# A change to a kernel

A Trainium2 kernel in raw Bass. Each change is traced through the code before it is run; then its result is given, and at the end why.

## The inputs

From the reference program:

~~~python
D_MODEL = 1024
BATCH = 1
SEQ = 256
DEPTH = 2
D_FF = 2816
CHUNK = 128
A_GROUPS = 8
A_GROUP_DIM = 128
A_WIDTH = A_GROUPS * A_GROUP_DIM
B_HEAD_DIM = 64
B_WIDTH = D_MODEL
B_HEADS = B_WIDTH // B_HEAD_DIM
DECAY_LORA = 64
AAA_LORA = 64
MV_LORA = 32
GATE_WIDTH = 2 * D_MODEL
SHIFT_WIDTH_FIRST = 3 * B_WIDTH + DECAY_LORA + AAA_LORA
SHIFT_WIDTH_REST = SHIFT_WIDTH_FIRST + MV_LORA
IN_WIDTH_FIRST = GATE_WIDTH + 2 * A_WIDTH + SHIFT_WIDTH_FIRST
IN_WIDTH_REST = GATE_WIDTH + 2 * A_WIDTH + SHIFT_WIDTH_REST
NORM_EPS = 1e-6
LN_EPS = 1e-5
GN_EPS = 64e-5
_first_inputs = first_inputs
_narrow_inputs = first_inputs
N_MIXERS = 2
HEAD_DIM = 64
FOX_HEADS = D_MODEL // HEAD_DIM
DIL_HEADS = D_MODEL // HEAD_DIM
DIL_CONFIGS = ((128, 1), (512, 4), (2048, 16))
N_DIL_GROUPS = len(DIL_CONFIGS)
ROPE_THETA = 500000.0
ROPE_DIM = HEAD_DIM // 4
Q_BLOCK = 128
EPS = 1e-6
MACARON_WEIGHT = 0.5
N_SUBLAYERS = 3
N_FOX_LAYERS = (DEPTH + 1) // 2
N_DIL_LAYERS = DEPTH // 2
def setup_inputs(seed=0):
    out = dict(first_inputs(seed))
    for name, value in second_inputs(seed + 1).items():
        if name != "x":
            out[name + "_2"] = value
    return out
def setup_inputs(seed=0):
    import zlib
    import numpy as np
    out = dict(_drawn_inputs(seed))
    spreads = {}
    factors = {'mod_b_2': 8.0,
     'norm_g_2': 8.0,
     'fox_b_f_2': 2.909,
     'fox_q_g_2': 8.0,
     'fox_k_g_2': 8.0,
     'dil_q_g_2': 8.0,
     'dil_k_g_2': 8.0}
    for name, (base, spread) in spreads.items():
        noise = np.random.default_rng([zlib.crc32(name.encode()), seed]).standard_normal(out[name].shape)
        drawn = base * np.exp(spread * noise) if base else spread * noise
        out[name] = __import__('jax').numpy.asarray(drawn.astype(out[name].dtype))
    for name, factor in factors.items():
        out[name] = (out[name] * factor).astype(out[name].dtype)
    return out
~~~

## The kernel

This version passes the check below. Parts that the changes do not touch are left out, as marked.

~~~python
import numpy as np
import concourse.bass as bass
from concourse import mybir
F32 = mybir.dt.float32
F32R = mybir.dt.float32r
I32 = mybir.dt.int32
I8 = mybir.dt.int8
ALU = mybir.AluOpType
ACT = mybir.ActivationFunctionType
AX = mybir.AxisListType
P = 128
T = 256
D = 1024
DT = D // P
FF = 2816
FT = FF // P
# ... lines 17 to 30 left out
SUB = CH // 2
# ... lines 32 to 87 left out
def attention_steps(l):
    at = {}
    def after(half, step, n):
        at.setdefault(half, []).append((step, n))
# ... lines 92 to 134 left out
    for half in range(max(at) + 1):
        if half < halves:
            steps.append(("half", half))
        elif half < halves + 4:
            steps.append(("fill", half - halves))
        steps += sorted(at.get(half, []), key=lambda step: order.index(step[0]))
# ... lines 141 to 154 left out
class Plan:
    def __init__(self):
        self.uses = {}
        self.filled = {}
        self.emptied = {"act": 0, "dve": 0}
# ... lines 160 to 165 left out
    def use(self, key, engine, at_once=True):
        self.uses[key] = (len(self.order), engine)
        self.order.append(key)
        if at_once:
            self.fill(key)
            self.empty(key)
    def empty(self, key):
        engine = self.uses[key][1]
        self.emptied[engine] += 1
        self.uses[key] += (self.emptied[engine],)
# ... lines 176 to 189 left out
def make_plan():
    p = Plan()
    def ffn(i):
        p.stream(("ffn", i), FFN_UNITS)
        for j in range(FT):
            p.use(("gu", i, j), "dve")
            if i < MOD_NETWORKS and mod_done(j) is not None:
                MOD_AT["ffn", i, mod_done(j)] = len(MOD_AT)
        for d in range(DT // 2):
            p.use(("down", i, d), "dve")
            if i < MOD_NETWORKS:
                MOD_AT["ffn", i, MOD_FFN + d] = len(MOD_AT)
    for l in range(2):
        ffn(2 * l)
        p.stream(("mix", l), 37)
        for s in range(13):
            p.use(("shift", l, s), "dve" if s < EARLY_UNITS else "act")
        for s in range(4):
            p.use(("z", l, s), "dve")
        for s in range(4):
            p.use(("a", l, s), "act")
        if l:
            for s in range(4):
                p.use(("vr", l, s), "act")
        p.use(("kksum", l), "dve", at_once=False)
        for s in range(4):
            p.use(("va", l, s), "act")
# ... lines 217 to 219 left out
            if s >= 2:
                for n in (2 * s - 4, 2 * s - 3):
                    p.use(("kkb", l, n), "dve")
        for s in range(4):
            p.use(("u", l, s), "act")
            if s == 1:
                for n in range(2):
                    p.use(("wsum", l, n), "dve")
            if s >= 2:
                for n in (2 * s - 4, 2 * s - 3):
                    p.use(("bonus", l, n), "dve")
        for s in range(4):
            p.use(("vt", l, s), "act")
        p.use(("cum", l, 0), "act")
        for c, i, a, b in SOLVE:
# ... lines 235 to 240 left out
            if a == "st":
                p.use(("y", l, c), "act", at_once=False)
# ... lines 243 to 245 left out
            if b == "score0":
                p.use(("kbt", l, c + 1), "act")
            if b and b[:5] == "score":
                for hh in range(2):
                    p.use(("score", l, c + 1, 2 * int(b[5]) + hh), "dve")
            stage, s = group_norm_at(c, i)
            if stage in ("mean", "var"):
                p.use(("g" + stage, l, s), "dve")
            if c < 0 and i == SGU_STEP:
                for n in range(4):
                    p.use(("sgu", l, n), "dve")
            if b and i == GATE_STEPS[0]:
                p.use(("gate", l, c + 1), "act", at_once=False)
            if b and i == GATE_STEPS[-1]:
                p.fill(("gate", l, c + 1))
            if c == DT - 1:
                for n, steps in enumerate(PA_STEPS):
                    if i == steps[0]:
                        p.use(("pa", l, n), "dve", at_once=False)
                    if i == steps[-1]:
                        p.fill(("pa", l, n))
            if i == CUM_STEP and c + 2 < DT:
                p.use(("cum", l, c + 2), "act")
        p.empty(("pa", l, 1))
        p.use(("gmean", l, 3), "dve")
        p.use(("pa", l, 2), "dve", at_once=False)
        p.fill(("pa", l, 2))
# ... lines 273 to 283 stand in the diff
        ffn(2 * l + 1)
    for l in range(2):
        ffn(4 + 2 * l)
        p.stream(("mix", 2 + l), (13, 36)[l])
        for step, n in ATTENTION[l]:
            if step == "half" and n % 2 == 0:
                p.use(("tile", l, n // 2), "dve" if TILES[l][n // 2][0] == "f" else "act", at_once=False)
            elif step == "half":
                p.fill(("tile", l, n // 2))
            elif step == "copy" and TILES[l][n][0] != "f":
                p.empty(("tile", l, n))
            elif step == "gate":
                p.empty(("tile", 0, 0))
            elif step == "decay":
                p.use(("decay", 0), "dve")
        p.stream(("out", 2 + l), 4)
        for d in range(4):
            p.use(("out", 2 + l, d), "dve")
        ffn(5 + 2 * l)
    for i in range(MOD_NETWORKS):
        done = 0
# ... lines 305 to 326 left out
def build_program(nc, src, out):
# ... lines 328 to 345 left out
    v_first = place("v_first", [P, DT, T])
# ... lines 347 to 380 left out
    bonus = v_first
# ... lines 382 to 406 left out
    yb_hi = over("yb_hi", [P, DT, T], 8, F32R)
    yb_lo = over("yb_lo", [P, DT, T], 0, F32R)
# ... lines 409 to 442 left out
    sv = nc.alloc_psum_tensor("solve_banks", [P, 5, 512], F32)
# ... lines 444 to 463 left out
    halves_used = signal("halves_used")
    lin_filled = signal("lin_filled")
    emptied = {"act": signal("emptied_by_act"), "dve": signal("emptied_by_dve")}
# ... lines 467 to 516 left out
    yb_ready = signal("yb_ready")
# ... lines 518 to 544 left out
    def add_piece(last_of=None):
# ... lines 546 to 550 left out
        else:
            piece_free.append((lin_filled, PLAN.filled[last_of]))
# ... lines 553 to 555 left out
    def add_half(last_of=None):
        if last_of is None:
            used_halves[0] += 1
            half_free.append((halves_used, used_halves[0]))
        else:
            half_free.append((lin_filled, PLAN.filled[last_of]))
# ... lines 562 to 570 left out
    for l in range(2):
# ... lines 572 to 575 left out
        add_units((k, l, s) for k in ("pa", "pb") for s in range(4))
# ... lines 577 to 604 left out
    def wait_filled(eng, key):
        eng.wait_ge(lin_filled, PLAN.filled[key])
        return lin[:, PLAN.uses[key][0] % 3, :]
    def wait_emptied(eng, key):
        _, engine, count = PLAN.uses[key]
        eng.wait_ge(emptied[engine], count)
    def pairs(bank):
        return bank.rearrange("p (a t) -> p a t", a=2)
# ... lines 613 to 663 left out
    with nc.Block() as block:
# ... lines 665 to 738 left out
        def _(act):
# ... lines 740 to 745 left out
            def keep_ahead(w, ahead=AHEAD):
                while next_half[0] <= min(w + ahead, HALVES - 1):
                    n = next_half[0]
                    item = PLAN.item_of["unit", n // 2]
                    act.wait_ge(raw_loaded[item % RAW_SLOTS], 16 * (item // RAW_SLOTS + 1))
                    if n >= SPLIT_SLOTS:
                        act.wait_ge(*half_free[n - SPLIT_SLOTS])
                    nc.scalar.activation(split[:, n % SPLIT_SLOTS, 0, :],
                                         raw[:, item % RAW_SLOTS, (n % 2) * HALF * P:(n % 2 + 1) * HALF * P],
                                         ACT.Copy).then_inc(hi_ready, 1)
                    next_half[0] += 1
# ... lines 757 to 789 left out
            def rough_high(n, i):
                x_wait(act, n, i)
                if n >= 7 and i == 0:
                    act.wait_ge(gains_ready, n - 6)
                    nc.scalar.activation(rough[:, 0, :, T:T + 2], shift_row(n), ACT.Copy)
                for c in (2 * i, 2 * i + 1):
                    ins = nc.scalar.activation(rough[:, 0, c, 0:T], x[:, c, :], ACT.Copy, scale=gain_of(n, c))
                ins.then_inc(rough_hi, 1)
            def split_h(n):
                m = n if n < 6 else n - 1
                for s, tiles in enumerate(NORM_STEPS):
# ... lines 801 to 803 left out
                    c = tiles[0]
                    if n < 6:
                        nc.scalar.activation(h[:, 0, c:c + len(tiles), :],
                                             pieces[:, c // 2 % 2, c % 2:c % 2 + len(tiles), :], ACT.Copy)\
                            .then_inc(h_hi_ready, 1)
                    else:
                        for c in tiles:
# ... lines 811 to 813 left out
            def ffn(i):
                base = FFN_AT[i]
                norm(ffn_norm(i))
                for j in range(FT):
# ... lines 818 to 825 left out
                    if not early:
                        wait_filled(act, ("gu", i, j))
                        nc.scalar.activation(units[:, n % 3, :, :], unit_banks(i, j)[:, :, T:2 * T], ACT.Copy)\
# ... lines 829 to 841 left out
            def hidden_high(i, j):
                n = FT * i + j
                gated(act, i, j)
                nc.scalar.activation(hidden[:, 0, j, :], product[:, n % 3, :], ACT.Copy).then_inc(hidden_hi, 1)
            def rwkv(l):
                base = MIX_AT[l]
                norm(3 * l + 1)
                for s in range(13):
                    keep_ahead(base + 2 * s + 1)
                    n = 13 * l + s
                    if s >= EARLY_UNITS:
                        bank = wait_filled(act, ("shift", l, s))
                        act.wait_ge(mixed, n - 1)
                        nc.scalar.activation(raw_shift[:, n % 2, :, 1:T + 1], pairs(bank), ACT.Copy)\
                            .then_inc(emptied["act"], 1)
# ... lines 857 to 866 left out
                for s in range(4):
# ... lines 868 to 871 left out
                    ins.then_inc(emptied["act"], 1)
                if l:
                    for s in range(4):
# ... lines 875 to 880 left out
                        ins.then_inc(emptied["act"], 1)
                key_square(l, 2)
                key_square(l, 3)
                for s in range(4):
# ... lines 885 to 892 left out
                    ins.then_inc(emptied["act"], 1)
                for s in range(4):
# ... lines 895 to 910 left out
                    nc.scalar.activation(u_[:, 2 * s:2 * s + 2, :], pairs(bank), ACT.Gelu_apprx_tanh)\
                        .then_inc(emptied["act"], 1)
                wait_emptied(act, ("bonus", l, 3))
                for s in range(4):
                    bank = wait_filled(act, ("vt", l, s))
                    nc.scalar.activation(v_[:, 2 * s:2 * s + 2, :], pairs(bank), ACT.Copy)\
                        .then_inc(emptied["act"], 1)
                gates = base + 2 * 21
                proj = gates + 2 * DT
                solve("cum", l, 0)
                for c, i, a, b in SOLVE:
                    if b and i == GATE_TAKEN:
                        bank = wait_filled(act, ("gate", l, c + 1))
                        act.wait_ge(scaled, DT * l + c + 2)
                        nc.scalar.activation(gate_sig[:, :, c + 1, :], pairs(bank), ACT.Sigmoid)\
                            .then_inc(emptied["act"], 1)
                    if a:
                        solve(a, l, c)
                    if b:
                        solve(b, l, c + 1)
                    stage, s = group_norm_at(c, i)
                    if stage:
                        group_norm(stage, l, s)
                    if c < 0 and i == SGU_HIGH:
                        act.wait_ge(ya_temp, 4 * l + 4)
                        for n in range(4):
                            nc.scalar.activation(ya_hi[:, 2 * n:2 * n + 2, :], u_[:, 2 * n:2 * n + 2, :], ACT.Copy)\
                                .then_inc(ya_hi_ready, 1)
                    if b and i in SPLIT_STEPS:
                        keep_ahead(gates + 2 * (c + 1) + 1, 1 + SPLIT_STEPS.index(i))
                    if c == DT - 1 and i in PA_SPLITS:
                        keep_ahead(proj + PA_SPLITS[i], 0)
                    if i == CUM_STEP and c + 2 < DT:
                        solve("cum", l, c + 2)
                group_norm("square", l, 3)
                keep_ahead(proj + 4)
# ... lines 947 to 964 stand in the diff
            def key_square(l, s):
                act.wait_ge(kk_scaled, 4 * l + s + 1)
                square(("kk", l, s), kk[:, 2 * s:2 * s + 2, :])
            def group_norm(stage, l, s):
                w = slice(2 * s, 2 * s + 2)
                if stage == "square":
                    wait_emptied(act, ("gmean", l, s))
                    nc.scalar.activation(k_[:, w, :], r_[:, w, :], ACT.Square).then_inc(group_squared, 1)
                elif stage == "root":
                    root(k_[:, w, :], k_[:, w, :])
                elif stage == "high":
                    act.wait_ge(yb_temp, 4 * l + s + 1)
                    nc.scalar.activation(yb_hi[:, w, :], r_[:, w, :], ACT.Copy).then_inc(yb_hi_ready, 1)
            def solve(stage, l, c):
                q, b = DT * l + c, c % 2
                n = q // 2
                z_bank, zlast_bank = (bank.rearrange("p (a t) -> p a t", a=4) for bank in
                                      (sv[:, 2 * b, 4 * SUB:8 * SUB], sv[:, 2 * b + 1, 0:4 * SUB]))
                if stage == "cum":
                    bank = wait_filled(act, ("cum", l, c))
                    cum = bank[:, 0:NCH * (CH + 1)].rearrange("p (j t) -> p j t", j=NCH)
# ... lines 986 to 988 left out
                    nc.scalar.activation(e_neg[:], cum, ACT.Exp, scale=-1.0).then_inc(emptied["act"], 1)
                elif stage == "score0":
                    bank = wait_filled(act, ("kbt", l, c))
                    nc.scalar.activation(kbt[:, b, :, :], bank[:, 0:2 * P].rearrange("p (a t) -> p a t", a=2),
                                         ACT.Copy).then_inc(emptied["act"], 1)
                elif stage == "zlast":
                    act.wait_ge(z_done[b], 6 * n + 6)
                    nc.scalar.activation(z_[0:SUB, b, :, :], zlast_bank[0:SUB], ACT.Copy).then_inc(z_ready[b], 1)
                    act.wait_ge(t_ready[b], 6 * n + 6)
                    nc.scalar.activation(q_full[SUB:CH, b, :, 0:SUB], tq[SUB:CH, b, 1, :, :], ACT.Copy)
                    for hh in range(2):
                        ins = nc.scalar.activation(q_full[0:SUB, b, 2 * hh:2 * hh + 2, SUB:CH],
                                                   tq[0:SUB, b, 1, 2 * (1 - hh):2 * (2 - hh), :], ACT.Copy)
                    ins.then_inc(q_copied[b], 1)
                elif stage[0] == "z":
                    act.wait_ge(z_done[b], 6 * n + int(stage[1]) + 1)
                    nc.scalar.activation(z_[:, b, :, :], z_bank, ACT.Copy).then_inc(z_ready[b], 1)
                elif stage == "y":
                    bank = wait_filled(act, ("y", l, c))
                    nc.scalar.activation(r_[:, c, :], bank[:, 0:T], ACT.Copy).then_inc(emptied["act"], 1)
            def attention(l):
# ... lines 1010 to 1016 left out
                for step, n in ATTENTION[l]:
                    if step == "half":
# ... lines 1019 to 1034 left out
                    elif step == "turn":
# ... lines 1036 to 1039 left out
                        for i in range(2):
                            gain = col("fox_g", i) if l == 0 else col("dil_g", 2 * g + i)
                            ins = nc.scalar.activation(qk[:, s % 2, g, i, :, :], sv[:, 2 + i, :], ACT.Copy, scale=gain)
# ... lines 1043 to 1053 left out
                    elif step == "probs":
# ... lines 1055 to 1059 left out
                        nc.scalar.activation(pt[:, n % 2, :, 0:w], sv[:, 2:4, 0:w], ACT.Copy).then_inc(turn_read, 1)
                    elif step == "o":
                        act.wait_ge(values_done, TASKS * l + 2 * n + 2)
                        nc.scalar.activation(o_hi[:, n, :], o_bank, ACT.Copy).then_inc(o_hi_ready, 1)
# ... lines 1064 to 1066 left out
            def copy_tile(l, n):
# ... lines 1068 to 1071 left out
                if kind == "v":
                    if s >= 2:
                        act.wait_ge(values_done, TASKS * l + 4 * (s - 1))
                    nc.scalar.activation(vtok[:, s % 2, g, :, :], bank, ACT.Copy).then_inc(emptied["act"], 1)
# ... lines 1076 to 1082 left out
                nc.scalar.activation(qk_tok[:, m % 2, i, :], bank, ACT.Copy).then_inc(emptied["act"], 1)
# ... lines 1084 to 1100 left out
        def _(dve):
# ... lines 1102 to 1108 left out
            def keep_ahead(w, ahead=AHEAD):
                while next_half[0] <= min(w + ahead, HALVES - 1):
                    n = next_half[0]
                    item = PLAN.item_of["unit", n // 2]
                    dve.wait_ge(hi_ready, n + 1)
                    V.tensor_tensor(split[:, n % SPLIT_SLOTS, 1, :],
                                    raw[:, item % RAW_SLOTS, (n % 2) * HALF * P:(n % 2 + 1) * HALF * P],
                                    split[:, n % SPLIT_SLOTS, 0, :].bitcast(F32), ALU.subtract).then_inc(lo_ready, 1)
                    next_half[0] += 1
# ... lines 1118 to 1133 left out
            def norm(n):
# ... lines 1135 to 1151 left out
                for s, tiles in enumerate(NORM_STEPS):
# ... lines 1153 to 1167 left out
                    c = tiles[0]
                    if n < 6:
                        V.tensor_tensor(h[:, 1, c:c + len(tiles), :],
                                        pieces[:, c // 2 % 2, c % 2:c % 2 + len(tiles), :],
                                        h[:, 0, c:c + len(tiles), :].bitcast(F32), ALU.subtract).then_inc(h_ready, 1)
                    else:
                        for c in tiles:
# ... lines 1175 to 1202 left out
            def ffn(i):
                base = FFN_AT[i]
                norm(ffn_norm(i))
                for j in range(FT):
# ... lines 1207 to 1213 left out
                    elif not early:
                        dve.wait_ge(rest_copied, LATE.index((i, j)) + 1)
                        V.tensor_tensor(units[:, n % 3, :, :], unit_banks(i, j)[:, :, 0:T], units[:, n % 3, :, :],
                                        ALU.add)\
                            .then_inc(emptied["dve"], 1)
# ... lines 1219 to 1242 left out
            def first_unit(i, j):
                wait_filled(dve, ("gu", i, j))
                banks, n = unit_banks(i, j), FT * i + j
                if ffn_norm(i) >= 7:
                    V.tensor_copy(unit_bias[:, n % 3, :].unsqueeze(2), banks[:, :, T:T + 1])
                V.tensor_tensor(units[:, n % 3, :, :], banks[:, :, 0:T], wide(rstd[:], 2), ALU.mult)\
                    .then_inc(emptied["dve"], 1)
                wait_emptied(dve, ("gu", i, j))
            def residual(key, c, factor, which):
                bank = pairs(wait_filled(dve, key))
                if key[0] == "down":
# ... lines 1254 to 1265 left out
                    ins.then_inc(emptied["dve"], 1)
                elif factor is not None:
                    V.scalar_tensor_tensor(x[:, c:c + 2, :], bank, factor, x[:, c:c + 2, :], ALU.mult, ALU.add)\
                        .then_inc(emptied["dve"], 1)
                else:
# ... lines 1271 to 1275 left out
                    ins.then_inc(emptied["dve"], 1)
            def rwkv(l):
# ... lines 1278 to 1280 left out
                for s in range(13):
                    keep_ahead(base + 2 * s + 1)
                    n = 13 * l + s
                    if s < EARLY_UNITS:
                        bank = wait_filled(dve, ("shift", l, s))
                        V.tensor_tensor(raw_shift[:, n % 2, :, 1:T + 1], pairs(bank), wide(rstd[:], 2), ALU.mult)\
                            .then_inc(emptied["dve"], 1)
# ... lines 1288 to 1309 left out
                for s in range(4):
                    bank = wait_filled(dve, ("z", l, s))
                    V.tensor_tensor(decay[:, s // 2, (s % 2) * 512:(s % 2 + 1) * 512], bank,
                                    w0_b[:, (s % 2) * 512:(s % 2 + 1) * 512], ALU.add).then_inc(emptied["dve"], 1)
                if l:
                    for s in range(4):
                        wait_emptied(dve, ("vr", l, s))
                        vs = v_[:, 2 * s:2 * s + 2, :]
                        link(V.tensor_tensor(diff[:], v_first[:, 2 * s:2 * s + 2, :], vs, ALU.subtract))
# ... lines 1319 to 1326 left out
                V.tensor_scalar(kkn[:], bank[0:HEADS, 0:T], 1e-24, None, ALU.max).then_inc(emptied["dve"], 1)
# ... lines 1328 to 1352 left out
                for n in range(2):
                    bank = wait_filled(dve, ("wsum", l, n))
                    for g in range(4 * n, 4 * n + 4):
                        t = slice(g * CH, (g + 1) * CH)
                        ins = V.scalar_tensor_tensor(bs_b[:, t], bank[:, (g % 4) * CH:(g % 4 + 1) * CH],
                                                     ln_b1024[:, g:g + 1], bs_b[:, t], ALU.mult, ALU.add)
                    ins.then_inc(emptied["dve"], 1)
# ... lines 1360 to 1369 left out
                proj = gates + 2 * DT
                solve("cum_a", l, 0)
                solve("cum_b", l, 0)
                for c, i, a, b in SOLVE:
# ... lines 1374 to 1377 left out
                    stage, s = group_norm_at(c, i)
                    if stage:
                        group_norm(stage, l, s)
                    if i in CUM_PARTS and c + 2 < DT:
                        solve(CUM_PARTS[i], l, c + 2)
                    if c < 0:
                        spatial(i, l)
                    if c == DT - 1 and i in PA_SPLITS:
                        keep_ahead(proj + PA_SPLITS[i], 0)
                    if c == DT - 1 and i == PA_TAKEN:
                        first_product(l, 0)
                    if c == DT - 1 and i in MOD_DOTS:
                        mod_dot(MOD_AT["solve", l], MOD_DOTS[i])
                    if b and i in SPLIT_STEPS:
                        keep_ahead(gates + 2 * (c + 1) + 1, 1 + SPLIT_STEPS.index(i))
                first_product(l, 1)
                group_norm("mean", l, 3)
                keep_ahead(proj + 4)
                for stage in ("var", "invert0", "invert1", "invert2", "invert3"):
                    group_norm(stage, l, 3)
                first_product(l, 2)
# ... lines 1399 to 1405 stand in the diff
                    keep_ahead(proj + 8 + 2 * s + 1)
                    w = slice(2 * s, 2 * s + 2)
                    bank = wait_filled(dve, ("pb", l, s))
                    V.tensor_tensor(diff[:], pairs(bank), gate_sig[:, 1, w, :], ALU.mult).then_inc(emptied["dve"], 1)
                    wait_emptied(dve, ("pb", l, s))
                    V.tensor_tensor(merged[:, w, :], merged[:, w, :], diff[:], ALU.add).then_inc(merged_ready, 1)
                    dve.wait_ge(merged_hi, 4 * l + s + 1)
                    V.tensor_tensor(h[:, 1, w, :], merged[:, w, :], h[:, 0, w, :].bitcast(F32), ALU.subtract)\
                        .then_inc(merged_split, 1)
                for d in range(4):
                    keep_ahead(OUT_AT[l] + 2 * d + 1)
                    early_rest(("out", l), d)
                    residual(("out", l, d), 2 * d, 1.0, None)
            def first_product(l, s):
                w = slice(2 * s, 2 * s + 2)
                bank = wait_filled(dve, ("pa", l, s))
                wait_emptied(dve, ("gate", l, DT - 1))
                V.tensor_tensor(merged[:, w, :], pairs(bank), gate_sig[:, 0, w, :], ALU.mult)\
                    .then_inc(emptied["dve"], 1)
            def group_norm(stage, l, s):
                w = slice(2 * s, 2 * s + 2)
                o = k_[:, w, :]
                if stage == "mean":
                    wait_emptied(dve, ("y", l, 2 * s + 1))
                    bank = wait_filled(dve, ("gmean", l, s))
                    V.scalar_tensor_tensor(r_[:, w, :], pairs(bank), -1.0 / HD, r_[:, w, :], ALU.mult, ALU.add)\
                        .then_inc(emptied["dve"], 1)
                elif stage == "var":
                    bank = wait_filled(dve, ("gvar", l, s))
                    V.tensor_scalar(o, pairs(bank), 1.0 / HD, GN_EPS, ALU.mult, ALU.add).then_inc(emptied["dve"], 1)
# ... lines 1436 to 1453 left out
                elif stage == "rest":
                    dve.wait_ge(yb_hi_ready, 4 * l + s + 1)
                    V.tensor_tensor(yb_lo[:, w, :], r_[:, w, :], yb_hi[:, w, :].bitcast(F32), ALU.subtract)\
                        .then_inc(yb_ready, 1)
            def unit_keys(l, s):
                w = slice(2 * s, 2 * s + 2)
                bank = wait_filled(dve, ("kkb", l, s))
                V.tensor_tensor(kk[:, w, :], kk[:, w, :], pairs(bank), ALU.mult).then_inc(emptied["dve"], 1)
# ... lines 1462 to 1468 left out
            def spatial(i, l):
                if i == SGU_STEP:
                    for s in range(4):
# ... lines 1472 to 1477 left out
                        ins.then_inc(emptied["dve"], 1)
# ... lines 1479 to 1494 left out
            def spatial_rest(l, s):
                w = slice(2 * s, 2 * s + 2)
# ... lines 1497 to 1499 left out
            def bonus_of(l, s):
                bank = wait_filled(dve, ("bonus", l, s))
                w = slice(2 * s, 2 * s + 2)
                V.tensor_tensor(bonus[:, w, :], pairs(bank), v_[:, w, :], ALU.mult).then_inc(emptied["dve"], 1)
            def solve(stage, l, c):
# ... lines 1505 to 1509 left out
                if stage == "cum_a":
# ... lines 1511 to 1513 left out
                    for sub in range(2):
                        t = slice(SUB * sub, SUB * (sub + 1))
# ... lines 1516 to 1524 left out
                elif stage[:5] == "score":
                    j = int(stage[5])
                    for hh in range(2):
                        bank = wait_filled(dve, ("score", l, c, 2 * j + hh))
                        V.tensor_tensor(gbk[b][:, 2 * hh + j, :].rearrange("p (a t) -> p a t", a=2),
                                        bank.rearrange("p (a t) -> p a t", a=2), wide(mask, 2), ALU.mult)\
                            .then_inc(emptied["dve"], 1)
# ... lines 1532 to 1534 left out
                elif stage == "seed":
                    dve.wait_ge(cleared[b], n + 1)
                    dve.wait_ge(p_done[b], 7 * n + 1)
                    for straight in range(2):
                        for h_ in range(2):
                            a = slice(2 * (h_ ^ 1 ^ straight), 2 * (h_ ^ 1 ^ straight) + 2)
# ... lines 1541 to 1554 left out
                elif stage == "st":
                    dve.wait_ge(rec_pe, 5 * q + 3)
                    for hh in range(2):
                        w = slice(64 * hh, 64 * hh + 64)
# ... lines 1559 to 1567 left out
            def attention(l):
# ... lines 1569 to 1599 left out
                for step, n in ATTENTION[l]:
                    if step == "half":
# ... lines 1602 to 1604 left out
                    elif step == "gate":
                        bank = wait_filled(dve, ("tile", 0, 0))[:, 0:NCH * HEADS].rearrange("p (j n) -> p j n", j=NCH)
                        V.tensor_tensor(ls[:], bank, wide(bf_b[:], NCH), ALU.add).then_inc(emptied["dve"], 1)
# ... lines 1608 to 1616 left out
                    elif step == "decay":
                        bank = wait_filled(dve, ("decay", 0))
                        V.tensor_copy(decays[:], bank[:, 0:T]).then_inc(emptied["dve"], 1)
# ... lines 1620 to 1703 left out
        def _(pe):
            M = nc.tensor.matmul
            def bank_for(key):
                n = PLAN.uses[key][0]
                if n >= 3:
                    wait_emptied(pe, PLAN.order[n - 3])
                return lin[:, n % 3, :]
            def half_ready(w):
                pe.wait_ge(lo_ready, w + 1)
                return split[:, w % SPLIT_SLOTS, :, :]
            def three(o, w_hi, w_lo, a_hi, a_lo, start, stop, skip=False):
                M(o, w_hi, a_hi, start=start, stop=False, skip_group_check=skip)
                M(o, w_hi, a_lo, start=False, stop=False, skip_group_check=skip)
                return M(o, w_lo, a_hi, start=False, stop=stop, skip_group_check=skip)
            def two_tiles(w, key, acts, ready=None):
                bank = bank_for(key)
                if ready is not None:
                    halves = [half_ready(w), half_ready(w + 1)]
                    for k in range(DT):
                        ready(k)
                        for i in range(2):
                            s = halves[i]
                            hi, lo = acts[i]
                            t = slice(k * P, (k + 1) * P)
                            ins = three(bank[:, i * T:(i + 1) * T], s[:, 0, t], s[:, 1, t], hi[:, k, :], lo[:, k, :],
                                        k == 0 and i == 0, k == DT - 1 and i == 1, skip=True)
                            if k == DT - 1:
                                ins.then_inc(halves_used if i == 0 else lin_filled, 1)
                    return
                for i in range(2):
                    s = half_ready(w + i)
                    hi, lo = acts[i]
                    for k in range(DT):
                        t = slice(k * P, (k + 1) * P)
                        ins = three(bank[:, i * T:(i + 1) * T], s[:, 0, t], s[:, 1, t], hi[:, k, :], lo[:, k, :],
                                    k == 0, k == DT - 1)
                    if i == 0:
                        ins.then_inc(halves_used, 1)
                ins.then_inc(lin_filled, 1)
            HH = (h[:, 0, :, :], h[:, 1, :, :])
            def tokens_major(w, key, width):
                bank = bank_for(key)
                for i in range(2):
                    s = half_ready(w + i)
                    for j in range(NCH):
                        o = bank[:, j * width:(j + 1) * width]
                        for k in range(4):
                            m = slice(k * 2 * P, k * 2 * P + width)
# ... lines 1752 to 1758 left out
                    if i == 0:
                        ins.then_inc(halves_used, 1)
                ins.then_inc(lin_filled, 1)
            def first_tiles(w, key, n, j):
                halves = [half_ready(w), half_ready(w + 1)]
# ... lines 1764 to 1767 left out
                else:
                    bank = bank_for(key)
# ... lines 1770 to 1773 left out
                for i, k in order:
# ... lines 1775 to 1782 left out
                    t, m = slice(k * P, (k + 1) * P), o.shape[-1]
                    ins = three(o, s[:, 0, t], s[:, 1, t], rough[:, 0, k, 0:m], rough[:, 1, k, 0:m],
                                k == 0 and (own or i == 0), k == DT - 1 and (own or i == 1), skip=True)
                    if k == DT - 1:
                        ins.then_inc(halves_used if i == 0 else lin_filled, 1)
# ... lines 1788 to 1792 left out
            def unit_tiles(w, i, j, ready):
                unit_free(i, j)
                banks = unit_banks(i, j)
                order = [(e, k) for k in range(DT) for e in range(2)] if ready else \
                    [(e, k) for e in range(2) for k in range(DT)]
                halves = [half_ready(w), half_ready(w + 1)] if ready else []
                for e, k in order:
                    if ready and e == 0:
                        ready(k)
                    if not ready and k == 0:
                        halves.append(half_ready(w + e))
                    s, t = halves[e], slice(k * P, (k + 1) * P)
                    M(pairs(banks[:, e, :]), s[:, 0, t], h[:, :, k, :], start=k == 0, stop=False)
                    ins = M(banks[:, e, 0:T], s[:, 1, t], h[:, 0, k, :], start=False, stop=k == DT - 1)
                    if k == DT - 1:
                        ins.then_inc(halves_used if e == 0 else lin_filled, 1)
# ... lines 1809 to 1826 left out
            def ffn(i):
# ... lines 1828 to 1837 left out
                for d in range(4):
# ... lines 1839 to 1842 left out
                    for e in range(2):
                        bank = down_banks(d)[:, e, :]
                        for k in range(FT):
                            flat = (2 * d + e) * FT + k
                            w = base + flat // HALF
                            if flat % HALF == 0:
                                half_ready(w)
# ... lines 1850 to 1852 left out
                            t = slice(flat % HALF * P, (flat % HALF + 1) * P)
                            M(pairs(bank), s[:, 0, t], hidden[:, :, k, :], start=k == 0, stop=False)
                            ins = M(bank[:, 0:T], s[:, 1, t], hidden[:, 0, k, :], start=False, stop=k == FT - 1)
                            last = e == 1 and k == FT - 1
                            if last:
                                ins.then_inc(lin_filled, 1)
                            elif flat % HALF == HALF - 1:
                                ins.then_inc(halves_used, 1)
                    early_sums(("down", i), d)
            def transposes(key, t):
                bank = bank_for(key)
# ... lines 1864 to 1867 left out
                ins.then_inc(lin_filled, 1)
            def rwkv(l):
# ... lines 1870 to 1879 left out
                for s in range(4):
                    bank = bank_for(("z", l, s))
                    j = s // 2
                    M(bank, lora[0:64, 0, j * CH:(j + 1) * CH], w2a2[0:64, (s % 2) * 512:(s % 2 + 1) * 512],
                      start=True, stop=True).then_inc(lin_filled, 1)
                for s in range(4):
                    bank = bank_for(("a", l, s))
# ... lines 1887 to 1890 left out
                    ins.then_inc(lin_filled, 1)
                if l:
                    for s in range(4):
                        bank = bank_for(("vr", l, s))
# ... lines 1895 to 1898 left out
                        ins.then_inc(lin_filled, 1)
                bank = bank_for(("kksum", l))
                key_sums(l, bank, (0, 1))
                for s in range(4):
# ... lines 1903 to 1905 left out
                    if s >= 2:
                        pe.wait_ge(kk_rooted, l + 1)
                        for n in (2 * s - 4, 2 * s - 3):
                            bank = bank_for(("kkb", l, n))
# ... lines 1910 to 1915 left out
                            ins.then_inc(lin_filled, 1)
                for s in range(4):
                    two_tiles(base + 2 * (17 + s), ("u", l, s), (HH, HH))
                    if s == 1:
                        pe.wait_ge(zeroed, l + 1)
                        for n in range(2):
                            bank = bank_for(("wsum", l, n))
                            M(bank, mean_w, ws_t[:, 4 * n:4 * n + 4, :], start=True, stop=True).then_inc(lin_filled, 1)
                    if s >= 2:
                        for n in (2 * s - 4, 2 * s - 3):
                            bank = bank_for(("bonus", l, n))
                            pe.wait_ge(rk_ready, 4 * l + n + 1)
                            M(bank, head_w, bonus[:, 2 * n:2 * n + 2, :], start=True, stop=True)\
                                .then_inc(lin_filled, 1)
# ... lines 1930 to 1934 left out
                proj = gates + 2 * DT
                YA, YB = (ya_hi, ya_lo), (yb_hi, yb_lo)
                solve("cum", l, 0)
                for c, i, a, b in SOLVE:
                    if c == DT - 1 and i == 0:
                        pe.wait_ge(ya_ready, 4 * l + 4)
                    if a:
                        solve(a, l, c)
                    if b:
                        solve(b, l, c + 1)
                    stage, s = group_norm_at(c, i)
                    if stage:
                        group_norm(stage, l, s)
                    if c < 0 and i == SGU_STEP:
                        spatial(l)
                    if b and i in GATE_STEPS:
                        part_products(("gate", l, c + 1), gates + 2 * (c + 1), HH, i, GATE_STEPS)
                    if c == DT - 1:
                        for n, steps in enumerate(PA_STEPS):
                            if i in steps:
                                part_products(("pa", l, n), proj + 2 * n, YA, i, steps)
                    if i == CUM_STEP and c + 2 < DT:
                        solve("cum", l, c + 2)
                group_norm("mean", l, 3)
# ... lines 1959 to 1970 stand in the diff
                              (lambda k: pe.wait_ge(merged_split, 4 * l + k // 2 + 1)) if d == 0 else None)
                    early_sums(("out", l), d)
            def part_products(key, w, acts, i, steps):
                n = i - steps[0]
                first, last = TPU * n // len(steps), TPU * (n + 1) // len(steps)
                bank = bank_for(key) if first == 0 else lin[:, PLAN.uses[key][0] % 3, :]
                hi, lo = acts
                for f in range(first, last):
                    i, k = divmod(f, DT)
                    s = half_ready(w + i)
                    t = slice(k * P, (k + 1) * P)
                    ins = three(bank[:, i * T:(i + 1) * T], s[:, 0, t], s[:, 1, t], hi[:, k, :], lo[:, k, :],
                                k == 0, k == DT - 1)
                    if f == DT - 1:
                        ins.then_inc(halves_used, 1)
                if last == TPU:
                    ins.then_inc(lin_filled, 1)
            def key_sums(l, bank, pairs_):
                for s in pairs_:
                    p = PIECE["kk", l, s]
                    pe.wait_ge(squared, p + 1)
# ... lines 1992 to 1995 left out
                    ins.then_inc(piece_used if s < 3 else lin_filled, 1)
            def spatial(l):
                pe.wait_ge(va_ready, l + 1)
                for s in range(4):
                    bank = bank_for(("sgu", l, s))
# ... lines 2001 to 2004 left out
                    ins.then_inc(lin_filled, 1)
            def group_norm(stage, l, s):
                w = slice(2 * s, 2 * s + 2)
                if stage == "mean":
                    bank = bank_for(("gmean", l, s))
                    wait_emptied(pe, ("y", l, 2 * s + 1))
                    M(bank, head_w, r_[:, w, :], start=True, stop=True).then_inc(lin_filled, 1)
                elif stage == "var":
                    bank = bank_for(("gvar", l, s))
                    pe.wait_ge(group_squared, 4 * l + s + 1)
                    M(bank, head_w, k_[:, w, :], start=True, stop=True).then_inc(lin_filled, 1)
            def solve(stage, l, c):
                q, b = DT * l + c, c % 2
                n = q // 2
                zb, pb, b4 = sv[:, 2 * b, :], sv[:, 2 * b + 1, :], sv[:, 4, :]
                part = lambda i: slice(i * CH, (i + 1) * CH)
                rbt, akt, rkt = (lambda i, a=a: gbk[b][:, i, part(a)] for a in (1, 2, 3))
                half = lambda i: slice(SUB * i, SUB * (i + 1))
# ... lines 2023 to 2025 left out
                if stage == "cum":
                    bank = bank_for(("cum", l, c))
# ... lines 2028 to 2030 left out
                    ins.then_inc(lin_filled, 1)
                elif stage[:5] == "score":
                    j = int(stage[5])
                    if j == 0:
                        pe.wait_ge(scaled, q + 1)
                        bank = bank_for(("kbt", l, c))
                        for a, t in enumerate((kappa, beta)):
                            ins = nc.tensor.transpose(bank[:, part(a)], t[:, 0, :], ident)
                        ins.then_inc(lin_filled, 1)
                    banks = [bank_for(("score", l, c, 2 * j + hh)) for hh in range(2)]
                    for a, t in enumerate((beta, kappa)):
                        for hh in range(2):
                            w = half(hh)
                            ins = M(banks[hh][:, 2 * a * CH:2 * (a + 1) * CH], t[w, j, :], ar[w, c % 3, j, :],
                                    start=True, stop=True)
                            if a:
                                ins.then_inc(lin_filled, 1)
                elif stage == "seed":
                    if n:
                        pe.wait_ge(q_final[b], n)
                    for j in range(NCH):
                        for sub in range(2):
                            for hh in range(2):
                                w, i = half(hh), 2 * hh + j
                                al, be = ar[w, c % 3, j, half(1 - sub)], beta[w, j, half(sub)]
                                a = slot(i, sub)
                                M(sv[half(sub), 2 * b + (hh == sub), half(a)], al, be, start=True, stop=True)
                                ins = M(sv[half(1 - sub), 2 * b + (hh != sub), half(4 + a)], be, al,
                                        start=True, stop=True)
                    ins.then_inc(p_done[b], 1)
                elif stage == "zlast":
                    pe.wait_ge(t_ready[b], 6 * n + 6)
                    w = half(0)
                    for i in range(4):
                        ins = M(pb[w, half(i)], gbk[b][w, i, half(0)], tq[w, b, 0, i, :], start=True, stop=True)
                    ins.then_inc(z_done[b], 1)
                elif stage == "plast":
                    pe.wait_ge(z_ready[b], 6 * n + 6)
                    w = half(0)
                    for i in range(4):
                        ins = M(zb[half(1), half(i)], z_[w, b, i, :], tq[w, b, 1, slot(i, 1), :], start=True, stop=True)
                    ins.then_inc(p_done[b], 1)
                elif stage[0] == "z":
                    pe.wait_ge(t_ready[b], 6 * n + int(stage[1]) + 1)
                    for i, sub in blocks:
                        w, a = half(sub), slot(i, sub)
                        ins = M(zb[half(1 - sub), half(4 + a)], gbk[b][w, i, half(1 - sub)], tq[w, b, 0, a, :],
                                start=True, stop=True)
                    ins.then_inc(z_done[b], 1)
                elif stage[0] == "p":
                    pe.wait_ge(z_ready[b], 6 * n + int(stage[1]) + 1)
                    for i, sub in blocks:
                        w, a = half(1 - sub), slot(i, sub)
                        z, qt = z_[w, b, a, :], tq[w, b, 1, a, :]
                        M(zb[half(sub), half(a)], qt, z, start=True, stop=True)
                        ins = M(pb[w, half(a)], z, qt, start=True, stop=True)
# ... lines 2087 to 2099 left out
                elif stage == "st":
# ... lines 2101 to 2103 left out
                    y = bank_for(("y", l, c))
                    for hh in range(2):
                        w = slice(64 * hh, 64 * hh + 64)
# ... lines 2107 to 2121 left out
                elif stage == "y":
# ... lines 2123 to 2125 left out
                    for hh in range(2):
                        w = slice(64 * hh, 64 * hh + 64)
# ... lines 2128 to 2131 left out
                    ins.then_inc(lin_filled, 1)
            def attention(l):
# ... lines 2134 to 2136 left out
                for step, n in ATTENTION[l]:
                    if step == "half":
# ... lines 2139 to 2143 left out
                    elif step == "decay":
                        bank = bank_for(("decay", 0))
# ... lines 2146 to 2148 left out
                        M(bank[:, P:2 * P], ls_row[:, 1, :], cum_rhs[:, 0:P], start=False, stop=True,
                          skip_group_check=True).then_inc(lin_filled, 1)
# ... lines 2151 to 2181 left out
            def part_of_out(l, n, first, last):
                d, i = divmod(n, 2)
                s = half_ready(OUT_AT[2 + l] + n)
                key = ("out", 2 + l, d)
                bank = bank_for(key) if first == 0 and i == 0 else lin[:, PLAN.uses[key][0] % 3, :]
                for k in range(first, last):
                    pe.wait_ge(o_ready, DT * l + k + 1)
                    t = slice(k * P, (k + 1) * P)
                    ins = three(bank[:, i * T:(i + 1) * T], s[:, 0, t], s[:, 1, t], o_hi[:, k, :], o_lo[:, k, :],
                                k == 0 and i == 0, k == DT - 1 and i == 1, skip=True)
                if last == DT:
                    ins.then_inc(halves_used if i == 0 else lin_filled, 1)
            def tokens_half(w, key, i, width, ready=None):
                s = half_ready(w)
                bank = bank_for(key) if i == 0 else lin[:, PLAN.uses[key][0] % 3, :]
# ... lines 2197 to 2199 left out
                for j, k in order:
                    o = bank[:, j * width:(j + 1) * width]
                    m = slice(k * 2 * P, k * 2 * P + width)
# ... lines 2203 to 2210 left out
                ins.then_inc(halves_used if i == 0 else lin_filled, 1)
            def logits_of(l, n):
# ... lines 2213 to 2218 left out
                w = [slice(64 * hh, 64 * hh + 64) for hh in range(2)]
# ... lines 2220 to 2263 left out
def constants():
# ... lines 2265 to 2299 left out
    for j in range(NCH):
        rows = slice(j * CH, (j + 1) * CH)
# ... lines 2302 to 2305 left out
def kernel(**inputs):
# ... lines 2307 to 2310 left out
    def tiles(w):
# ... lines 2312 to 2322 left out
    def ffn(gate, up, w_down):
        stream.extend(units(zip(tiles(gate), tiles(up))))
        stream.extend(down(w_down))
    for l in range(2):
# ... lines 2327 to 2329 left out
        w = tiles(np.concatenate([w_in, np.zeros((D, 58 * P - w_in.shape[1]), w_in.dtype)], 1))
        pa, pb = tiles(a["w_proj_a"][l]), tiles(a["w_proj_b"][l])
# ... lines 2332 to 2336 left out
        for t in (pa, pb):
            stream.extend(units((t[n], t[n + 1]) for n in range(0, DT, 2)))
        wo = tiles(a["w_out"][l])
# ... lines 2340 to 2342 left out
    for l in range(2):
# ... lines 2344 to 2348 left out
        wo = tiles(w_o)
# ... lines 2350 to 2399 left out
~~~

## The check

Each version is built for the chip and then run in the instruction-level simulator with its race detector on. The run must end, and the outputs must be finite and agree with the reference within bounds. A version can fail by a data race, a semaphore race, a deadlock, NaN or inf, wrong values, a read of memory that it has not written, or a refusal by the build. The simulator fills memory that was never written with NaN and refuses most reads of bytes that still belong to an earlier tile.

## Change 1, to the kernel above

~~~diff
--- before.py
+++ after.py
@@ -273,11 +273,11 @@
         p.use(("gvar", l, 3), "dve")
         p.empty(("pa", l, 2))
         p.use(("pa", l, 3), "dve")
-        if l == 0:
-            for s in range(4):
-                p.use(("vback", l, s), "act")
         for s in range(4):
             p.use(("pb", l, s), "dve")
+            if l == 0 and s == 1:
+                for m in range(4):
+                    p.use(("vback", l, m), "act")
         p.stream(("out", l), 4)
         for d in range(4):
             p.use(("out", l, d), "dve")
@@ -947,18 +947,18 @@
                 group_norm("root", l, 3)
                 keep_ahead(proj + 6)
                 group_norm("high", l, 3)
-                keep_ahead(proj + 7)
-                if l == 0:
-                    for s in range(4):
-                        bank = wait_filled(act, ("vback", l, s))
-                        nc.scalar.activation(v_first[:, 2 * s:2 * s + 2, :], pairs(bank), ACT.Copy)\
-                            .then_inc(emptied["act"], 1)
+                keep_ahead(proj + 10)
                 wait_filled(act, ("gate", l, DT - 1))
                 for s in range(4):
                     keep_ahead(proj + 8 + 2 * s + 1)
                     act.wait_ge(merged_ready, 4 * l + s + 1)
                     nc.scalar.activation(h[:, 0, 2 * s:2 * s + 2, :], merged[:, 2 * s:2 * s + 2, :], ACT.Copy)\
                         .then_inc(merged_hi, 1)
+                    if l == 0 and s == 1:
+                        for m in range(4):
+                            bank = wait_filled(act, ("vback", l, m))
+                            nc.scalar.activation(v_first[:, 2 * m:2 * m + 2, :], pairs(bank), ACT.Copy)\
+                                .then_inc(emptied["act"], 1)
                 for d in range(4):
                     keep_ahead(OUT_AT[l] + 2 * d + 1)
                     early_square(("out", l), d)
@@ -1399,7 +1399,7 @@
                 keep_ahead(proj + 6)
                 for stage in ("scale", "affine", "bonus"):
                     group_norm(stage, l, 3)
-                keep_ahead(proj + 7)
+                keep_ahead(proj + 8)
                 group_norm("rest", l, 3)
                 first_product(l, 3)
                 for s in range(4):
@@ -1959,12 +1959,23 @@
                 two_tiles(proj + 4, ("pa", l, 2), (YA, YA))
                 group_norm("var", l, 3)
                 two_tiles(proj + 6, ("pa", l, 3), (YA, YA))
+                banks = [bank_for(("pb", l, s)) for s in range(2)]
+                for tiles in (range(DT - 2), range(DT - 2, DT)):
+                    pe.wait_ge(yb_ready, 4 * l + (3 if tiles[0] == 0 else 4))
+                    for s in range(2):
+                        for i in range(2):
+                            half = half_ready(proj + 8 + 2 * s + i)
+                            for k in tiles:
+                                t = slice(k * P, (k + 1) * P)
+                                ins = three(banks[s][:, i * T:(i + 1) * T], half[:, 0, t], half[:, 1, t], yb_hi[:, k, :],
+                                            yb_lo[:, k, :], k == 0 and i == 0, k == DT - 1 and i == 1, skip=True)
+                            if k == DT - 1:
+                                ins.then_inc(halves_used if i == 0 else lin_filled, 1)
                 if l == 0:
                     pe.wait_ge(yb_temp, 4)
                     for s in range(4):
                         transposes(("vback", l, s), v_)
-                pe.wait_ge(yb_ready, 4 * l + 4)
-                for s in range(4):
+                for s in (2, 3):
                     two_tiles(proj + 8 + 2 * s, ("pb", l, s), (YB, YB))
                 for d in range(4):
                     two_tiles(OUT_AT[l] + 2 * d, ("out", l, d), (HH, HH),
~~~

### Trace

1. The hunks, in order.
   - `make_plan`: the four `vback` uses (l == 0) move from before `pb` 0 to after `pb` 1. This alters bank indices in `lin`, `lin_filled` counts and predecessors.
   - ACT: `keep_ahead(proj + 7)` becomes `proj + 10`, and the `vback` copies into `v_first` move after the `merged_hi` step s == 1.
   - DVE: `keep_ahead(proj + 7)` becomes `proj + 8`, ahead of `rest` 3.
   - PE: `pb` 0 and 1 run interleaved in two passes, tiles 0..5 and then 6..7, holding two banks and the halves proj+8..proj+11. The `vback` transposes follow, then `pb` 2 and 3 through `two_tiles`.

2. Does the PE take banks in plan order? The plan near the end reads gmean3, pa2, gvar3, pa3, pb0, pb1, vback0..3, pb2, pb3 for l = 0. The PE calls `bank_for` for pb0 and pb1, then transposes 0..3, then pb2 and pb3: the same order. With `lin[:, n % 3, :]`, pb0 and pb1 sit in different banks.

3. Predecessors, by `PLAN.order[n - 3]`: pb0 needs pa2 emptied, pb1 needs gvar3, vback0 needs pa3, vback1 needs pb0, vback2 needs pb1, vback3 needs vback0, pb2 needs vback1, pb3 needs vback2. DVE empties gvar3 in `var`, pa2 in `first_product(l, 2)` and pa3 in `first_product(l, 3)`, none of which needs `pb`. It empties pb0 and pb1 after their fills. ACT empties vback after `merged_ready` 2, which needs only pb0 and pb1. pb2 then follows. No circle runs through the banks.

4. Do the fill counts match? In the second pass the order is s=0 i=0 (`halves_used`), s=0 i=1 (`lin_filled`), s=1 i=0 (`halves_used`), s=1 i=1 (`lin_filled`). In the first pass k ends at 5, so `if k == DT - 1` adds nothing. Plan fills are pb0, pb1, vback0..3, pb2, pb3, the same sequence. `emptied["act"]` receives only vback here, in order m = 0..3; `emptied["dve"]` keeps pa3, pb0..pb3.

5. The accumulation: `start` is true only for k == 0 and i == 0. The Trainium skill's PSUM page says a first matmul clears the written bits over its whole 2 KiB bank, and a later one without the flag overwrites where the bit is clear. Columns 256..511 (i=1) therefore begin by overwriting, then add. The two groups of one bank share a single clear, and pb1's clear touches another bank. Pass two at k = 6, 7 carries `start=False` and stops at k == 7, i == 1. Products are complete: 6 + 2 tiles for each i and s.

6. Is the first pass reading finished `yb`? Tiles 0..5 are w slices 0, 1, 2; `rest` adds one to `yb_ready` per slice, and the wait is 4*l + 3 (3, then 7). Tiles 6 and 7 wait 4*l + 4. `rest` itself waits `yb_hi_ready`, so the ACT write of `yb_hi` is ordered through it. The s = 3 stages are issued after the SOLVE loop, so slice 3 is the fourth increment, provided that loop covers slices 0..2; `group_norm_at` is not printed, but slices and counts were already paired in `4 * l + s + 1`.

7. The moved `vback` copies overwrite `v_first`, which is `bonus`. Could the DVE still be reading `bonus`? `pe.wait_ge(yb_temp, 4)` remains before the transposes, and ACT waits for their fills. Its inner stages are not printed, but the wait is the same and the copies only move later.

8. The transposes now read `v_` while `merged` and `h` are written. `merged` slices were already written by `first_product` with no wait after vback. `h` serves as the gate operand `HH` during the solve, when `v_` is live too. `h` is written only after `pb` 0 fills, long after all `HH` gates: `wait_filled(act, ("gate", l, DT - 1))` stays. `v_first` is finished before pb3 can fill, since pb3 waits on vback2 and vback3 is copied next on ACT; the next reader is layer 1, behind later ACT work. The placement of those tensors is not printed.

9. Now the halves. The PE needs lo of proj+8..proj+11 before pb0 fills. DVE reaches proj+8+AHEAD before `rest`, then proj+9+AHEAD at s = 0, and only then waits for pb0. With AHEAD of 1, lo of proj+11 would never be made: DVE waits on pb0 and the PE waits on DVE. With 2, the s = 0 call reaches proj+11 exactly. With 3, the first call already does. The value is on an unprinted line. The passing code likely requires at least 1. The calls `keep_ahead(gates + 2 * (c + 1) + 1, 1 + SPLIT_STEPS.index(i))` spread smaller reaches explicitly, which fits a default above 1 without proving it.

10. Does DVE's `keep_ahead(proj + 8)` wait for something after `rest`? It needs hi of proj+8+AHEAD, so half proj+8+AHEAD-SPLIT_SLOTS must be free. Halves through proj+7 are freed by pa3, which needs only gmean3 emptied. Freeing proj+8 needs pass two, hence `yb_ready` 4, hence `rest`. So this is safe when SPLIT_SLOTS exceeds AHEAD; equality would lock. Four slots at least are needed to hold four halves. SPLIT_SLOTS is also unprinted.

11. ACT's `keep_ahead(proj + 10)` comes after `high` 3, so the `yb_hi_ready` that DVE's `rest` waits for is not held by it. With four slots and AHEAD of 2 it reaches proj+12 and waits for proj+8, which the PE frees at pass two, start of s=0. That needs proj+11, whose hi is split earlier in the same loop; DVE makes the lo at its s = 0 call. With AHEAD of 3 it waits for proj+9, freed by pb0's fill. Both end without further ACT work, and the order high-then-keep-ahead is what keeps this open.

12. For l = 1 no vback exists; pb2 waits pa3 and pb3 waits pb0, both emptied by DVE before it needs them. ACT's loop only waits `merged_ready`.

13. Weighing: bank order, counts, accumulation and `yb` waits all close on printed lines. The riskiest new access is the four-half residency with DVE reaching only `proj + 8` before `rest`; it closes by `keep_ahead(proj + 8 + 2 * s + 1)` at s = 0 for AHEAD of 2 or more and at least one more slot than that, with no fewer than four. A deadlock is the alternative should the unprinted constants be smaller. No printed line shows a failure, so the forecast is a pass.

Verdict before the run: it passes the check (chance of passing: 70 in 100).

### Result

The version passed the check. It also gave the right result on a Trainium2 chip.

## Why change 1 passed

A near version deadlocked:

~~~text
DeadlockException: Deadlock detected!
simulate(): machine quiescent with 36 timeline(s) still parked — deadlock:
  core 0 I-1164: parked on SemWait { wait: SyncWait { sync_type: semaphore, id: 111, ant_name: Some("small_loaded"), wait_mode: sem_ge_imm, wait_value: Some(160), wait_reg: None }, receive_overhead_ns: 35 }
  core 0 I-17463: parked on SemWait { wait: SyncWait { sync_type: semaphore, id: 117, ant_name: Some("emptied_by_dve"), wait_mode: sem_ge_imm, wait_value: Some(93), wait_reg: None }, receive_overhead_ns: 29 }
[cut]
~~~

From that version to this one:

~~~diff
--- before.py
+++ after.py
@@ -949,9 +949,4 @@
                 group_norm("high", l, 3)
                 keep_ahead(proj + 10)
-                if l == 0:
-                    for s in range(4):
-                        bank = wait_filled(act, ("vback", l, s))
-                        nc.scalar.activation(v_first[:, 2 * s:2 * s + 2, :], pairs(bank), ACT.Copy)\
-                            .then_inc(emptied["act"], 1)
                 wait_filled(act, ("gate", l, DT - 1))
                 for s in range(4):
@@ -960,4 +955,9 @@
                     nc.scalar.activation(h[:, 0, 2 * s:2 * s + 2, :], merged[:, 2 * s:2 * s + 2, :], ACT.Copy)\
                         .then_inc(merged_hi, 1)
+                    if l == 0 and s == 1:
+                        for m in range(4):
+                            bank = wait_filled(act, ("vback", l, m))
+                            nc.scalar.activation(v_first[:, 2 * m:2 * m + 2, :], pairs(bank), ACT.Copy)\
+                                .then_inc(emptied["act"], 1)
                 for d in range(4):
                     keep_ahead(OUT_AT[l] + 2 * d + 1)
~~~

It could most easily have broken where ACT copies `vback` out while DVE and ACT hand `merged` slices to each other. By `PLAN.order[n - 3]` the bank of vback2 needs pb1 emptied. DVE empties pb1 only on trip s = 1, after `dve.wait_ge(merged_hi, 4 * l + s + 1)` of trip s = 0. ACT must therefore raise `merged_hi` to 1 before it waits for vback2. The placement `if l == 0 and s == 1:` does that: ACT has raised it to 2 before its first vback wait.

In the near version all four vback waits stood before that loop. ACT waits for vback2's fill, PE waits for DVE to empty pb1, and DVE waits for `merged_hi` from ACT. The parked wait on `emptied_by_dve` at 93 (I-17463) is likely PE's wait for pb1; the cut message names neither engine nor key. The `small_loaded` entry names no line of this circle.

The kernel before the change filled the vbacks before pb0 and copied them on ACT before the `merged_hi` loop, and no vback bank waited on a `pb`. The deciding rule comes from the code: three rotating banks and in-order engine programs. The pass shows only that this order ends and is correct, on the simulator and on the chip as reported.

The trace in hindsight. Step 3 decided it: vback2 needs pb1, and ACT copies after `merged_ready` 2. It is false in "which needs only pb0 and pb1": DVE raises `merged_ready` to 2 only after it has waited for `merged_hi` 1 from ACT, the handshake that closes the near circle; step 13 put the main risk on half residency instead.

Step 8's reason for "`v_first` is finished before pb3 can fill" is not enough: the bank of pb3 waits only on vback2, which makes three of four copies sure. pb3 also needs half proj+15, which ACT can split before the vback3 copy only if `AHEAD` is 4 or more, so the unprinted value decides whether the statement holds. ACT's next loop trip orders it before `merged_hi` 3.

Step 10 is false in "needs only gmean3 emptied": pa3 also waits `half_ready` for proj+6 and proj+7, and follows `group_norm("var", l, 3)` on PE. Step 12 is false in "ACT's loop only waits `merged_ready`": the `keep_ahead` in that loop can also wait on `raw_loaded` and on a free half.

Steps 6, 7, 8, 9, 10 and 11 rested on left-out lines. The result settles that `AHEAD` and `SPLIT_SLOTS` suffice, without showing their values.

To carry over. When bank uses move between rotating PSUM banks, find each moved use's predecessor three places back, and check that the engine emptying that predecessor can get there without a signal that the reader of the moved use raises only after that read.
